# A change to a kernel

A Trainium2 kernel in raw Bass. Each change is traced through the code before it is run; then its result is given, and at the end why.

## The inputs

From the reference program:

~~~python
D_MODEL = 1024
BATCH = 1
SEQ = 512
DEPTH = 1
DEC_BATCH = 8
DEC_SEQ = 8
PAST_LEN = 1024
PAGE_SIZE = 128
HEAD_DIM = 64
MIX_WIDTH = D_MODEL
GROUP_WIDTH = MIX_WIDTH // 4
N_GROUP_HEADS = GROUP_WIDTH // HEAD_DIM
H_RWKV = N_GROUP_HEADS
H_FOX = N_GROUP_HEADS
H_MOBA = N_GROUP_HEADS
H_SB = N_GROUP_HEADS
H_ATT = H_FOX + H_MOBA + H_SB
RWKV_DECAY_RANK = 64
RWKV_A_RANK = 64
RWKV_GATE_RANK = 128
N_RWKV_COLS = 3 * GROUP_WIDTH + RWKV_DECAY_RANK + RWKV_A_RANK + RWKV_GATE_RANK
N_IN = N_RWKV_COLS + 3 * H_ATT * HEAD_DIM + H_FOX
D_FF = 4 * D_MODEL
MOBA_BLOCK = 256
MOBA_TOPK = 3
Q_BLOCK = 128
MOBA_Q_BLOCK = 64
RMS_EPS = 1e-6
RWKV_GN_EPS = 64e-5
RWKV_DECAY_OFFSET = 0.5
FORGET_BIAS = 3.0
POOL_NUM = 5
POOL_DEN = 4
kernel_name = 'hybrid_rwkv7_fox_moba_stickbreaking_step'
~~~

The reference program's inputs, by name, type and shape:

~~~text
x_prompt: float32 [1, 512, 1024]
x_sample: float32 [8, 8, 1024]
cache_kv: float32 [1, 80, 128, 2, 12, 64]
cache_logf: float32 [1, 80, 128, 4]
state_wkv: float32 [1, 8, 4, 64, 64]
state_shift: float32 [1, 8, 1024]
page_table: int32 [8, 8]
attn_norm: float32 [1, 1024]
w_in: float32 [1, 1024, 3332]
rwkv_mu: float32 [1, 1024]
rwkv_w0: float32 [1, 256]
rwkv_w_up: float32 [1, 64, 256]
rwkv_a0: float32 [1, 256]
rwkv_a_up: float32 [1, 64, 256]
rwkv_g_up: float32 [1, 128, 256]
rwkv_k_k: float32 [1, 256]
rwkv_k_a: float32 [1, 256]
rwkv_r_k: float32 [1, 4, 64]
rwkv_gn_w: float32 [1, 256]
rwkv_gn_b: float32 [1, 256]
q_norm: float32 [1, 8, 64]
k_norm: float32 [1, 8, 64]
b_forget: float32 [1, 4]
w_out: float32 [1, 1024, 1024]
mlp_norm: float32 [1, 1024]
w_mlp_up: float32 [1, 1024, 4096]
w_mlp_down: float32 [1, 4096, 1024]
~~~

## The kernel

This version passes the check below. Parts that the changes do not touch are left out, as marked.

~~~python
from contextlib import ExitStack
import numpy as np
import concourse.bass as bass
from concourse import mybir
F32 = mybir.dt.float32
I32 = mybir.dt.int32
F32R = mybir.dt.float32r
ALU = mybir.AluOpType
ACT = mybir.ActivationFunctionType
AX = mybir.AxisListType
D = 1024
SEQ, DB, DT = 512, 8, 8
NS = DB * DT
T = SEQ + NS
# ... lines 15 to 38 left out
K_ID, K_ONE, K_CAU, K_STR, K_ID64 = 0, 128, 256, 384, 512
K_IOTA = 576
N_CST = 580
# ... lines 42 to 49 left out
def constants():
    p = np.arange(128)
    cst = np.zeros((128, N_CST), np.float32)
    cst[:, K_ID:K_ID + 128] = np.eye(128)
    cst[:, K_ONE:K_ONE + 128] = (p[:, None] // 64 == p[None, :] // 64)
    cst[:, K_CAU:K_CAU + 128] = np.where(p[None, :] <= p[:, None], 0, NEG)
    cst[:, K_STR:K_STR + 128] = np.where(p[None, :] < p[:, None], 0, NEG)
    q = p % 64
    t = np.arange(64)
    cst[:, K_ID64:K_ID64 + 64] = (q[:, None] == t[None, :])
# ... lines 60 to 86 left out
    cst[:, K_IOTA:K_IOTA + 4] = np.arange(1, 5)
    return cst, rc, sc, pcst
def build(nc, d, o):
    ctx = ExitStack()
    with ctx:
# ... lines 92 to 95 left out
        cst = sb("cst", [128, N_CST])
# ... lines 97 to 108 left out
        with ExitStack() as before:
            W, HM, QK, AR = (before.enter_context(nc.sbuf_tensor(n, shape, F32)) for n, shape in (
# ... lines 111 to 123 left out
        U = sb("U", [128, 16, T], F32R)
# ... lines 125 to 127 left out
        PS = ctx.enter_context(nc.psum_tensor("PS", [128, 8 * 512], F32))
        ident = cst[:, K_ID:K_ID + 128]
        ones_head = cst[:, K_ONE:K_ONE + 128]
# ... lines 131 to 145 left out
        xin = ARf[:, 2 * D:7 * D].rearrange("p (t c) -> p t c", t=5)
# ... lines 147 to 152 left out
        xs = ARf[:, 16 * T:16 * T + 5 * D].rearrange("p (t c) -> p t c", t=5)
# ... lines 154 to 160 left out
        rstd = small[:, 5:10]
# ... lines 162 to 238 left out
        in_const = sem("in_const")
        in_cst = sem("in_cst")
# ... lines 241 to 258 left out
        xs_ready = sem("xs_ready")
# ... lines 260 to 537 left out
        AFTER = {n: [("L", L_AT.index(n))] for n in L_AT}
        ORDER = []
        for n in range(A_FROM):
            ORDER += [("R", n)] + AFTER.get(n, [])
        PLAN = """
            As0 R23 R24 R25 Ap0 Ay0 As1 R26 R27 Ap1 R28 R29 Ay1 As2 R30 R31 R32 R33 R34 R35 R36 R37 R38 Ap2 Ay2 R39
            R40 As3 R41 R42 Ap3 R43 R44 Ay3 R45 R46 As4 R47 R48 Ap4 R49 Ay4 As5 R50 R51 R52 R53 R54 R55 R56 R57 Ap5
            R58 R59 R60 R61 R62 R63 R64 Ay5 As6 R65 Ap6 Ay6 As7 B0 R66 Ap7 R67 R68 B1 Ay7 R69 R70 As8 R71 R72 Ap8
            Ay8 As9 R73 R74 G0 G1 Ap9 G2 K0 G3 K1 G4 Ay9 K2 As10 K3 Ap10 Ay10 K4 As11 K5 Ap11 K6 Ay11 K7 As12 K8
            Ap12 K9 K10 K11 Ay12 K12 K13 As13 K14 Ap13 K15 Ay13 As14 K16 K17 K18 Ap14 K19 Ay14 K20 K21 K22 As15 K23
            K24 N0 S0 Ap15 Ay15 P0 M0 As16 K25 Ap16 K26 Q0 K27 Ay16 X0 K28 X1 K29 As17 K30 Ap17 Ay17 K31 As18 X2 K32
            K33 Ap18 K34 Ay18 K35 K36 As19 V0 K37 K38 V1 Ap19 K39 Ay19 K40 As20 K41 V2 V3 Ap20 Ay20 K42 As21 V4 K43
            Ap21 K44 V5 Ay21 K45 K46 As22 V6 K47 N1 Ap22 V7 Ay22 S1 As23 V8 Ap23 V9 Ay23 P1 As24 Ap24 F0 O0 T0 M1 X3
            Ay24 As25 Q1 Ap25 O1 X4 X5 Ay25 O2 V10 O3 V11 V12 V13 V14 V15 V16 V17 V18 V19 F1 T1
        """
        KINDS = [t.rstrip("0123456789") for t in PLAN.split()]
        ORDER += [(kind, int(t[len(kind):])) for kind, t in zip(KINDS, PLAN.split())]
        TURNED_EARLY = [next(i for what, i in ORDER[ORDER.index(("N", n)):] if what == "Ap") for n in range(NB_G)]
        PAGES = [(ORDER.index(("K", 3 * s)), "K", s) for s in range(NB_G * NPG)]
        PAGES += [(ORDER.index(("V", g * (NJ + 1) + p + 1)), "V", g * NPG + p) for g in range(NB_G) for p in range(NPG)]
        PAGES = [(kind, s) for at, kind, s in sorted(PAGES)]
        SPARE = {("V", NPG + 4): 4, ("V", NPG + 5): 5, ("V", NPG + 6): 6}
        RING = [x for x in PAGES if x not in SPARE]
        def page_slot(kind, s):
            return SPARE[kind, s] if (kind, s) in SPARE else RING.index((kind, s)) % 4
        def page_home(kind, s):
            return ring4[page_slot(kind, s)]
        def page_wait(eng, kind, s):
            at = page_slot(kind, s)
            same = [x for x in PAGES[:PAGES.index((kind, s)) + 1] if page_slot(*x) == at]
            eng.wait_ge(in_page[at], 64 * len(same))
        def load_pages(eng, kind, s):
            at = page_slot(kind, s)
            g, p = divmod(s, NPG)
            homes = [page_at(eng, (NG_B * g + bb) * NPG + p) for bb in range(NG_B)]
            if at == 4:
                eng.wait_ge(spt_ps, NJ)
            elif at > 4:
                eng.wait_ge(s_ps, NU)
                eng.wait_ge(zn_ps, 2)
            elif RING.index((kind, s)) >= 4:
                was, before = RING[RING.index((kind, s)) - 4]
                if was == "K":
                    eng.wait_ge(kt_ps, 6 * (before + 1))
                else:
                    eng.wait_ge(spv_ps, NJ * (before // NPG) + before % NPG + 1)
            for bb in range(NG_B):
                src = d["cache_kv"][0, homes[bb], :, int(kind == "V"), :, :]
                eng.dma_start(ring4[at][:, bb, :], src.rearrange("n t h c -> (n t) (h c)")).then_inc(in_page[at], 64 // NG_B)
        def load_forgets(eng, first, landed):
            for n in range(first, DB * NPG, 2):
                b, p = divmod(n, NPG)
                eng.dma_start(Call[4 * b:4 * b + 4, p * PAGE:(p + 1) * PAGE],
                              d["logf_t"][page_at(eng, n), :, :].rearrange("n h t -> (n h) t")).then_inc(landed, 16)
        def unit_of(u):
            s, x = divmod(u, 3)
            g, p = divmod(s, NPG)
            return s, g, p, x
        block = ctx.enter_context(nc.Block())
        @block.sync
        def _(sp):
# ... lines 599 to 605 stand in the diff
                    sp.wait_ge(*piece_used(i - 2))
                c0, cols = P_COLS[i]
                sp.dma_start(piece_raw(i), w_in[:, :, c0:c0 + cols]).then_inc(in_w[i % 2], 16)
            def load_mlp(q):
                if q >= 4 and quad_of(q - 2) is not None:
                    sp.wait_ge(s_lo, N_T + 4 * quad_of(q - 2) + 3)
                elif q >= 4:
                    sp.wait_ge(w_hi, split_at(q - 2))
                    sp.wait_ge(w_lo, split_at(q - 2))
                    r, i = divmod(q - 2, 8)
                    if i >= 4:
                        n, g = divmod(i - 4, 2)
                        sp.wait_ge(*((y_ps, 10 * r + 5 * n + 1) if g else (dn_used, 4 * r + 2 * n + 1)))
                landed = in_up[q] if q < 2 else in_raw[q % 2]
                sp.dma_start(mlp_place(Wraw, q), mlp[q]).then_inc(landed, 16)
            for n in range(3):
# ... lines 622 to 627 stand in the diff
            sp.wait_ge(xT_ps, 5)
            sp.dma_start(lora[:, 0:256], d["lora_wa"]).then_inc(in_lora, 16)
            sp.dma_start(lora[:, 256:512], d["rwkv_g_up"][0]).then_inc(in_lora, 16)
            sp.dma_start(knorm, d["k_norm"].rearrange("l h d -> l (h d)").to_broadcast([128, 512])).then_inc(in_kn, 16)
            for i in range(2, 9):
                load_piece(i)
            sp.wait_ge(qkv_ps, 30)
            sp.dma_start(rc[:, RC_KEPT:], d["rc"][:, RC_KEPT:]).then_inc(in_rc, 16)
            sp.dma_start(Wf[:, prompt_c:prompt_c + N_PC], d["pcst"]).then_inc(in_pc, 16)
            sp.dma_start(X4[:, 0:1024], d["s0"]).then_inc(in_s0, 16)
            sp.wait_ge(cT_ready, 1)
            sp.dma_start(sums_out, cT).then_inc(cT_out, 16)
            sp.wait_ge(cT_out, 16)
            for h in range(4):
                sp.dma_start(cb[:, h, :], sums_out[h:h + 1, :].to_broadcast([128, SEQ])).then_inc(in_cb, 16)
            sp.wait_ge(in_const, 16 * 2)
            load_forgets(sp, 0, in_lf)
            sp.wait_ge(c_ps, AT["U", 1] + 1)
            load_pages(sp, "K", 0)
            sp.wait_ge(masked_ready, 2)
            sp.dma_start(rc[:, 0:N_SC], d["sc"]).then_inc(in_sc, 16)
            sp.wait_ge(c_ps, AT["Y", 1] + 1)
            load_pages(sp, *PAGES[2])
            sp.wait_ge(c_ps, AT["SS", 1] + 1)
            load_pages(sp, "K", 1)
            sp.wait_ge(rw_done, 1)
            for kind, s in PAGES[3:-1]:
                load_pages(sp, kind, s)
            sp.wait_ge(pv_ps, NU)
            sp.dma_start(four(out_raw[1]), w_out_piece(1)).then_inc(in_wo[1], 16)
            load_pages(sp, *PAGES[-1])
            sp.wait_ge(spt_ps, NB_G * NJ)
            for i in range(2, 4):
                sp.dma_start(four(out_raw[i]), w_out_piece(i)).then_inc(in_wo[i], 16)
            sp.wait_ge(stored, 16 * 12)
            sp.wait_ge(yt_ps, NB_G)
            for t in OUT_TILES:
                sp.dma_start(x2[0:TILES[t][1], t, :], xrows(t)).then_inc(in_resid, 16)
            for q in range(2):
                load_mlp(q)
            sp.wait_ge(o_ps, 10)
            for q in range(2, NM):
                load_mlp(q)
            for i, (t0, nr) in enumerate(TILES):
                sp.wait_ge(y_ready, 10 * NR - 4 + i)
                sp.dma_start(orows("y", i, 0, D), x2[0:nr, i, :]).then_inc(y_stored, 16)
            sp.wait_ge(y_stored, 16 * 5)
            sp.wait_ge(stored, 16 * (5 + 5 + 2))
            sp.wait_ge(k_out, 16 * 5)
            sp.wait_ge(k_out1, 16 * 5)
            sp.wait_ge(shift_out, 16 * 2)
        @block.gpsimd
        def _(pool):
            pool.wait_ge(shift_ev, 1)
            pool.dma_start(o["shift_prompt"], shift_sb[0:1, :]).then_inc(shift_out, 16)
            pool.dma_start(o["shift_sample"], shift_sb[1:9, :]).then_inc(shift_out, 16)
            for g in (2, 3):
                pool.wait_ge(qk_normed, 5 * (g + 1))
                for i, (t0, nr) in enumerate(TILES):
                    c0 = (g - 2) * QC
                    pool.dma_start(orows("kv", i, c0, c0 + QC), ring[0:nr, g % 2, i, :]).then_inc((k_out, k_out1)[g - 2], 16)
            pool.wait_ge(qkv_ps, 30)
            pool.wait_ge(in_const, 16 * 2)
            load_forgets(pool, 1, in_lfp)
            pool.wait_ge(qkv_ev, 30)
            for i, (t0, nr) in enumerate(TILES):
                pool.dma_start(orows("kv", i, AW, 2 * AW).rearrange("n (h c) -> n h c", h=2),
                               ring[0:nr, :, i, :]).then_inc(stored, 16)
            pool.wait_ge(logf_ready, 1)
            for i, (t0, nr) in enumerate(TILES):
                pool.dma_start(orows("logf", i, 0, 4), logf[0:nr, 4 * i:4 * i + 4]).then_inc(stored, 16)
            pool.wait_ge(rw_done, 1)
            pool.dma_start(o["wkv_prompt"], X4[:, 3648:3776]).then_inc(stored, 16)
            pool.dma_start(o["wkv_sample"], X4[:, 0:1024]).then_inc(stored, 16)
            pool.wait_ge(zn_ps, 2)
            pool.wait_ge(zn_ev, 2)
            pool.dma_start(four(out_raw[0]), w_out_piece(0)).then_inc(in_wo[0], 16)
        @block.tensor
        def _(pe):
            mm, turn = nc.tensor.matmul, nc.tensor.transpose
            pe.wait_ge(in_cst, 16)
            def turn_row(i):
                t0, nr = TILES[i]
                pe.wait_ge(xs_ready, i + 1)
                if i >= 2:
# ... lines 713 to 723 stand in the diff
                mm(out, lH, rL, start=False, stop=False, skip_group_check=skip)
                return mm(out, lL, rH, start=False, stop=stop, skip_group_check=skip)
            def normed(k, t):
                return HR[:, k, t], hL[k // 6][:, k % 6, t]
            def tile(g, t):
                n, i = N_AT[g, t], g + 3
                t0, nr = TILES[t]
                if n >= 4:
                    pe.wait_ge(qkv_ev, n - 3)
                if n == 2:
                    pe.wait_ge(p_ready, 8)
                bank = (n % 4) * 512
                if t == 4:
                    piece_wait(pe, i)
                elif t == 0:
                    pe.wait_ge(g_hi, 3 + i)
                    pe.wait_ge(g_lo, 3 + i)
                for k in range(KT):
                    if t < 4:
                        last = mm3(PS[:, bank:bank + QW[g]], normed(k, slice(t0, t0 + nr)),
                                   (piece_hi(i)[:, k, :], piece_lo(i)[:, k, :]), k == 0, k == KT - 1)
                        continue
                    for rows, c0, c1 in ((slice(0, NS), 0, QH), (slice(64, 64 + NS), QH, QW[g])):
                        last = mm(PS[rows, bank:bank + c1 - c0], hs[k // 6][:, k % 6, :], piece_raw(i)[:, k, c0:c1],
                                  start=(k == 0), stop=(k == KT - 1), skip_group_check=True)
                last.then_inc(qkv_ps, 1)
            def mixed_half(m, a):
                i, c = m // 3, slice((m % 3) * 128, (m % 3 + 1) * 128)
                if m < 3 or m % 3 == 0:
                    pe.wait_ge(g_hi, m + 1 if m < 3 else 3 + i)
                    pe.wait_ge(g_lo, m + 1 if m < 3 else 3 + i)
                if m >= 3:
                    pe.wait_ge(p_ready, m - 2)
                out = pair((m + 1) % 3 + 1)
                for k in range(KT):
                    last = mm3(out[:, a, :], (piece_hi(i)[:, k, c], piece_lo(i)[:, k, c]),
                               normed(k, slice(a * 288, (a + 1) * 288)), k == 0, k == KT - 1)
                return last
            pe.wait_ge(hT_ready, 3)
            mixed_half(0, 0)
            turn_row(4)
            mixed_half(1, 0)
            pe.wait_ge(hT_ready, 5)
            mixed_half(0, 1).then_inc(p_ps, 1)
            mixed_half(1, 1).then_inc(p_ps, 1)
            for m in range(2, 8):
                if m == 7:
                    tile(0, 4)
                mixed_half(m, 0)
                mixed_half(m, 1).then_inc(p_ps, 1)
            def turn_qk(g, tiles):
                for t in tiles:
                    t0, nr = TILES[t]
                    r = g * 5 + t
                    pe.wait_ge(qk_normed, r + 1)
                    if r >= 4:
                        pe.wait_ge(tr_ev, r - 3)
                    base = (4 + r % 4) * 512
                    for j in range(3):
                        last = turn(PS[:, base + j * 128:base + j * 128 + nr],
                                    ring[0:nr, g % 2, t, j * 128:(j + 1) * 128], ident[0:nr, 0:nr])
                    last.then_inc(tr_ps, 1)
            def head_sums(j0, slot_n):
                for a in range(2):
                    j = j0 + a
                    if j >= 2:
                        pe.wait_ge(hs_ev, j - 1)
                    src = slot(slot_n)[:, a, :]
                    for hf in range(2):
                        last = mm(pair(2 + j % 2)[:, hf, :], ones_head, src[:, hf * 288:(hf + 1) * 288], start=True, stop=True)
                    last.then_inc(hs_ps, 1)
            def lora_products(a):
                if a == 0:
                    pe.wait_ge(lact, 2)
                    pe.wait_ge(in_lora, 32)
                    pe.wait_ge(shift_ev, 1)
                else:
                    pe.wait_ge(lora_ev, 2 * a)
                for hf in range(2):
                    cols = slice(hf * 288, (hf + 1) * 288)
                    if a == 2:
                        for j in range(2):
                            last = mm(pair(2 + j)[:, hf, :], lora[:, 256 + j * 128:256 + (j + 1) * 128], xm[:, 7, cols],
                                      start=True, stop=True)
                        continue
                    for i, rows in enumerate((slice(0, 64), slice(64, 128))):
                        last = mm(pair(2 + i)[:, hf, :], lora[rows, a * 128:(a + 1) * 128], xm[rows, 6, cols],
                                  start=True, stop=True)
                last.then_inc(lora_ps, 1)
            tile(0, 0)
            pe.wait_ge(p_ready, 8)
            for m in range(8):
                last = turn(PS[0:9, 2048 + m * 128:2048 + (m + 1) * 128], pT[:, m, SEQ - 1:T:DT], ident)
            last.then_inc(shift_ps, 1)
            tile(0, 1)
            tile(1, 4)
            for a, x in enumerate(((0, 2), (0, 3), (1, 0))):
                lora_products(a)
                tile(*x)
            tile(1, 1)
            pe.wait_ge(lora_ev, 6)
            turn_qk(0, range(4))
            tile(1, 2)
            turn_qk(0, [4])
            tile(2, 4)
            tile(1, 3)
            tile(2, 0)
            pe.wait_ge(kksq_ready, 1)
            pe.wait_ge(tr_ev, 5)
            head_sums(0, 12)
            tile(2, 1)
            pe.wait_ge(bonus_in, 1)
            head_sums(2, 13)
            tile(2, 2)
            pe.wait_ge(hs_ev, 4)
            turn_qk(1, range(4))
            tile(3, 4)
            turn_qk(1, [4])
            tile(2, 3)
            for g in (3, 4):
                for t in range(3):
                    tile(g, t)
                turn_qk(g - 1, range(4))
                tile(g + 1, 4)
                turn_qk(g - 1, [4])
                tile(g, 3)
            for t in range(4):
                tile(5, t)
            pe.wait_ge(ops_ready, 1)
            pe.wait_ge(qkv_ev, 30)
            def begin(kind, a, *after):
                n = AT[kind, a]
                need = max([AT[x, a] + 1 for x in after] + ([n - 1] if n >= 2 else []), default=0)
                evacuated(pe, need)
                return (n % 2) * 1024
            def per_chunk(base, a, A, B, chunks=range(NCH), start=True, stop=True):
                for c in chunks:
                    for h in (slice(0, 64), slice(64, 128)):
                        last = mm(PS[h, base + c * CH:base + (c + 1) * CH], chunked(A)[h, a, c, :],
                                  B(h, a, c) if callable(B) else chunked(B)[h, a, c, :], start=start, stop=stop)
                return last
            def eye(h, a, c):
                return cst[h, K_ID:K_ID + 128][:, h]
            def rwkv_products():
                for kind, A, B in (("LT", 8, 1), ("L", 1, 8), ("ArbT", 8, 4), ("LkT", 3, 1), ("ArkT", 3, 4),
                                   ("Vt", 6, eye), ("KQt", 1, eye), ("BEt", 9, eye), ("KEt", 5, eye)):
                    for a in range(2):
                        base = begin(kind, a)
                        per_chunk(base, a, A, B).then_inc(c_ps, 1)
                        yield
                for lev in range(5):
                    for a in range(2):
                        base = begin(f"W{lev}", a, "L" if lev == 0 else f"dX{lev - 1}", "KEt")
                        pe.wait_ge(ltm_ready, 2 * lev + a + 1)
                        per_chunk(base, a, 3, 2).then_inc(c_ps, 1)
                        yield
                    if lev < 4:
                        for a in range(2):
                            base = begin(f"dX{lev}", a, f"W{lev}")
                            per_chunk(base, a, 8, 5).then_inc(c_ps, 1)
                            yield
                    for a in range(2):
                        base = begin(f"dXT{lev}", a, f"W{lev}")
                        per_chunk(base, a, 5, 8).then_inc(c_ps, 1)
                        yield
                for kind, A, B, after in (("T1", 7, 14, ()), ("HT", 15, 8, ("dXT4",)), ("H", 8, 15, ()), ("G", 8, 9, ("T1",))):
                    for a in range(2):
                        base = begin(kind, a, *after)
                        per_chunk(base, a, A, B).then_inc(c_ps, 1)
                        yield
                for a in range(2):
                    base = begin("MT", a, "H")
                    per_chunk(base, a, 1, 17, range(8)).then_inc(c_ps, 1)
                    yield
                for a in range(2):
                    base = begin("N", a, "G")
                    for c in range(8):
                        per_chunk(base, a, 18, 14, [c], stop=False)
                        last = per_chunk(base, a, 17, 19, [c], start=False)
# ... lines 903 to 905 left out
                for c in range(1, 8):
                    n = AT[f"seq{c}", 0]
                    evacuated(pe, n)
                    for a in range(2):
                        for h in (slice(0, 64), slice(64, 128)):
                            last = mm(PS[h, (n % 2) * 1024 + a * 64:(n % 2) * 1024 + (a + 1) * 64],
                                      chunked(2)[h, a, c, :], chunked(5)[h, a, c, :], start=True, stop=True)
                    last.then_inc(c_ps, 1)
                    mm(PS[:, 512:768], ident, cst[:, 0:256], start=True, stop=True)
# ... lines 915 to 917 left out
                for a in range(2):
                    base = begin("U", a)
                    evacuated(pe, AT["seq7", 0] + 1)
                    per_chunk(base, a, 0, 5, range(1, 8))
                    for h in (slice(0, 64), slice(64, 128)):
                        for b in range(DB):
                            last = mm(PS[h, base + 8 * CH:base + 9 * CH], hexp[h, a, b, :], S0[h, a, b, :],
# ... lines 925 to 927 left out
                for a in range(2):
                    base = begin("Y", a, "U")
                    for c in range(NCH):
                        per_chunk(base, a, 9, 11, [c], stop=False)
                        if 1 <= c < 8:
                            per_chunk(base, a, 5, 4, [c], start=False, stop=False)
                        if c == 8:
                            for h in (slice(0, 64), slice(64, 128)):
                                for b in range(DB):
                                    c0 = SEQ + b * DT
                                    mm(PS[h, base + c0:base + c0 + DT], S0[h, a, b, :], slot(4)[h, a, c0:c0 + DT],
                                       start=False, stop=False, skip_group_check=True)
                        last = per_chunk(base, a, 14, 12, [c], start=False)
# ... lines 941 to 943 left out
                for a in range(2):
                    base = begin("SS", a)
                    for h in (slice(0, 64), slice(64, 128)):
                        mm(PS[h, base:base + 512], chunked(17)[h, a, 8, :], uexp[h, a, :, :], start=True, stop=False)
                        last = mm(PS[h, base:base + 512], chunked(18)[h, a, 8, :], hexp[h, a, :, :], start=False, stop=True)
                    last.then_inc(c_ps, 1)
                    yield
                for kind, src, after in (("GM", 6, "Y"), ("GV", 14, "GM")):
                    for a in range(2):
                        begin(kind, a, after)
                        out = pair(AT[kind, a] % 2)
                        for hf in range(2):
                            last = mm(out[:, hf, :], ones_head, slot(src)[:, a, hf * 288:(hf + 1) * 288], start=True, stop=True)
                        last.then_inc(c_ps, 1)
                        yield
            def log_sums(n):
                if n == 1:
                    pe.wait_ge(tr_ev, 20)
                    pe.wait_ge(logf_ready, 1)
                    for i in range(4):
                        turn(PS[0:4, 2048 + i * 128:2048 + (i + 1) * 128], logf[:, 4 * i:4 * i + 4], ident)
                    pe.wait_ge(lfx_ready, 1)
                    mm(PS[0:32, 2560:2560 + NS], lfx, ident[0:NS, 0:NS], start=True, stop=True).then_inc(lt_ps, 1)
            def scores(u):
# ... lines 968 to 976 left out
                for h in range(2):
                    rows = slice(64 * h, 64 * h + 64)
                    last = mm(PS[:, (4 + h) * 512:(4 + h) * 512 + nk], qT[rows, j, qt * 128:(qt + 1) * 128],
                              kT[rows, j, 0:nk], start=True, stop=True)
                last.then_inc(s_ps, 1)
            def turn_p(u):
# ... lines 983 to 992 left out
                for h in range(2):
                    for k in range(qt + 1):
                        last = turn(PS[:, (bank + h) * 512 + k * 128:(bank + h) * 512 + (k + 1) * 128],
                                    Pp[:, u % NP_, h, k * 128:(k + 1) * 128], ident)
                    last.then_inc(pt_ps, 1)
            def times_v(u):
                qt, j = UNITS[u]
                pe.wait_ge(pt_ev, 2 * (u + 1))
                for k in range(qt + 1):
                    for h in range(2):
                        last = mm(PS[64 * h:64 * h + 64, turned_at(u) * 512:turned_at(u) * 512 + 128], V(k, (2 * j + h) * HD, HD),
                                  PTp[:, h, k * 128:(k + 1) * 128], start=(k == 0), stop=(k == qt))
                last.then_inc(pv_ps, 1)
            def turn_keys(u):
# ... lines 1007 to 1009 left out
                for m in (2 * u, 2 * u + 1):
                    if m >= 2:
                        pe.wait_ge(kt_ev, m - 1)
                    for bb in range(NG_B):
                        last = turn(PS[:, (m % 2) * 512 + bb * 128:(m % 2) * 512 + (bb + 1) * 128],
                                    page_home("K", s)[:, bb, (m % 6) * 128:(m % 6 + 1) * 128], ident)
# ... lines 1016 to 1018 left out
            def forget(g, k0, n):
                mm(z_part(0, n), rc[0:32, S_HB + 128 * g:S_HB + 128 * (g + 1)], Call[:, k0:k0 + n], start=True, stop=False)
            def score_keys(u):
# ... lines 1022 to 1029 left out
                for k in range(2):
                    for bb in range(NG_B):
                        last = mm(z_part(x)[32 * bb:32 * bb + 32], qbd[:, 2 * x + k, NG_B * g + bb, :],
# ... lines 1033 to 1035 left out
            def score_new(g):
                for x in range(3):
# ... lines 1038 to 1041 left out
                    for k in range(2):
                        last = mm(z_part(x, NS), qbd[:, 2 * x + k, NG_B * g:NG_B * (g + 1), :], kT[:, 2 * x + k, SEQ:T],
                                  start=(k == 0 and x > 0), stop=(k == 1))
                last.then_inc(zn_ps, 1)
            def turn_probs(g, j):
# ... lines 1047 to 1052 left out
                for x in range(3):
                    last = turn(PS[0:nk, 3 * 512 + x * 128:3 * 512 + (x + 1) * 128], Z[g][x][:, j * 128:j * 128 + nk], ident)
                last.then_inc(spt_ps, 1)
            def times_values(g, j):
# ... lines 1057 to 1067 left out
                for x in range(3):
                    for bb in range(NG_B):
                        rows = slice(32 * bb, 32 * bb + 32)
                        cols = [(x * 256, 256)] if j < NPG or x != 1 else [(256, 128), (384, 128)]
                        for c0, cn in cols:
                            v = page_home("V", s)[:, bb, c0:c0 + cn] if j < NPG else V(4, c0, cn)[0:NS]
                            last = mm(PS[rows, 6 * 512 + c0:6 * 512 + c0 + cn],
# ... lines 1075 to 1077 left out
            def turn_result(g):
                pe.wait_ge(ys_ready, 3 * g + 3)
                for i in range(6):
                    last = turn(PS[:, 6 * 512 + i * 128:6 * 512 + (i + 1) * 128], Ys[:, i * 128:(i + 1) * 128], ident)
                last.then_inc(yt_ps, 1)
            def sample_output(g, ks):
                bank = o_bank(0, g)
                for kt in ks:
# ... lines 1086 to 1088 left out
                    for half, rows in enumerate((slice(0, NS), slice(64, 64 + NS))):
                        last = mm(PS[rows, bank * 512:bank * 512 + 256], mixT[:, kt, SEQ:T],
# ... lines 1091 to 1094 left out
            def early_output(t):
# ... lines 1096 to 1102 left out
                for k in range(4):
                    last = mm(PS[:, bank * 512:(bank + 1) * 512], mixT[:, k, t0:t0 + nr], four(out_raw[0])[:, k, :],
# ... lines 1105 to 1167 left out
            def turn_normed(p):
# ... lines 1169 to 1174 left out
                for k in range(KT):
                    last = turn(PS[:, h2_at(p, k):h2_at(p, k) + nr], xs[0:nr, i, k * 128:(k + 1) * 128], ident[0:nr, 0:nr])
# ... lines 1177 to 1187 left out
            def up_part(f, a):
# ... lines 1189 to 1194 left out
                for k in range(KT):
                    mm(out, wH[:, k, c], h2H[:, k, t], start=(k == 0), stop=False)
                    mm(out, wH[:, k, c], h2L[:, k, t], start=False, stop=False)
                pe.wait_ge(w_lo, q + 1)
                for k in range(KT):
                    last = mm(out, wL[:, k, c], h2H[:, k, t], start=False, stop=(k == KT - 1))
# ... lines 1201 to 1227 left out
            def quad(i):
                r, j = i // 4 + 1, i % 4
                X, Z, Y, B = (quad_bank(i, n) for n in range(4))
# ... lines 1231 to 1268 left out
            def down(r):
                for n in range(2):
                    for g in range(2):
# ... lines 1272 to 1278 left out
                        for at, t in enumerate(token_order(r, n)):
# ... lines 1280 to 1291 left out
                            for k in range(4):
# ... lines 1293 to 1298 left out
                                for h, rows in enumerate((slice(0, NS), slice(64, 64 + NS))):
                                    last = mm(PS[rows, bank * 512:bank * 512 + 256], us[:, kt, :],
# ... lines 1301 to 1314 left out
        def _(act):
# ... lines 1316 to 1322 left out
            link(f(rstd, ssq, ACT.Sqrt, scale=1.0 / D, bias=eps))
            def row_deviation(i):
                t0, nr = TILES[i]
                act.wait_ge(in_x[i], 16)
                f(xs[0:nr, i, :], xin[0:nr, i, :], ACT.Square, accum_out=ssq[0:nr, i:i + 1]).then_inc(squares, 1)
                act.wait_ge(squares, i + 1)
                f(rstd[0:nr, i:i + 1], ssq[0:nr, i:i + 1], ACT.Sqrt, scale=1.0 / D, bias=eps[0:nr]).then_inc(std_ready, 1)
# ... lines 1330 to 1601 left out
            def square_rows(p):
# ... lines 1603 to 1605 left out
                f(xs[0:nr, i, :], x2[0:nr, i, :], ACT.Square, accum_out=ssq[0:nr, i:i + 1]).then_inc(x2_ssq, 1)
                act.wait_ge(x2_ssq, p + 1)
                f(rstd[:, i:i + 1], ssq[:, i:i + 1], ACT.Sqrt, scale=1.0 / D, bias=eps).then_inc(x2_std, 1)
# ... lines 1609 to 1667 left out
                    act.wait_ge(u_lo, n - 1)
                square_u(n, relu[:, n % 2, :], uf[:, n % 2, :], us[:, n, :])
                if n % 2:
                    split_hi(n // 2 + 2)
                if n >= 4:
                    act.wait_ge(s_sum, n - 3)
                    src = t_block(Tf, (6, 5, 6, 7)[n - 4])
                    f(t_block(TF, n - 4), src, ACT.Copy).then_inc(s_hi, 1)
            split_hi(6)
            split_hi(7)
            form_hi(0, 0)
            form_hi(0, 1)
            for r in range(1, NR):
                for j in range(4):
                    i = 4 * (r - 1) + j
                    if j == 0:
                        form_hi(i, 2)
                    form_hi(i, 3)
                    if j:
                        relu_crossed(i - 1)
                        square_quad(i - 1, 1)
                    copy_p1(i)
                    if j:
                        square_quad(i - 1, 0)
                    if j < 3:
                        form_hi(i + 1, 0)
                        form_hi(i + 1, 1)
                    else:
                        split_hi(8 * r + 4)
                    relu_last(i)
                    relu_first(i)
                    if j < 3:
                        form_hi(i + 1, 2)
                relu_crossed(i)
                square_quad(i, 1)
                square_quad(i, 0)
                for at in range(5, 8):
                    split_hi(8 * r + at)
                if r < NR - 1:
                    form_hi(i + 1, 0)
                    form_hi(i + 1, 1)
        @block.vector
        def _(dve):
            steps = [0]
            def link(ins):
                steps[0] += 1
                ins.then_inc(v_step, 1)
                dve.wait_ge(v_step, steps[0])
            tt, ts, stt = nc.vector.tensor_tensor, nc.vector.tensor_scalar, nc.vector.scalar_tensor_tensor
            copy, red, recip = nc.vector.tensor_copy, nc.vector.tensor_reduce, nc.vector.reciprocal
            ttr = nc.vector.tensor_tensor_reduce
            MUL, ADD, SUB, MAX, MIN = ALU.mult, ALU.add, ALU.subtract, ALU.max, ALU.min
            def col(c):
                return prm[:, c:c + 1]
            link(nc.vector.memset(small[:, 0:128], 0.0))
            link(nc.vector.memset(small[:, 16:52], 1.0))
            link(nc.vector.memset(small[:, 264:300], 1.0))
            link(nc.vector.memset(eps, RMS_EPS))
            link(nc.vector.memset(onec, 1.0))
            nc.vector.memset(gneps, GN_EPS).then_inc(init, 1)
            def scale_input(i):
# ... lines 1729 to 1735 stand in the diff
                dve.wait_ge(xT_ps, i + 1)
                if i >= 2:
                    dve.wait_ge(hT_ready, i - 1)
                tt(hf[:, i % 2, :, 0:nr], PS[:, base:base + 1024].rearrange("p (k t) -> p k t", k=8)[:, :, 0:nr],
                   prm[:, C_AN:C_AN + 8].unsqueeze(2).to_broadcast([128, 8, nr]), MUL).then_inc(h_f, 1)
            def rows_low(i):
                t0, nr = TILES[i]
                dve.wait_ge(h_hi, i + 1)
                for n, k in enumerate((slice(0, 6), slice(6, 8))):
                    ins = tt(hL[n][:, :, t0:t0 + nr], hf[:, i % 2, k, 0:nr], HR[:, k, t0:t0 + nr].bitcast(F32), SUB)
                ins.then_inc(hT_ready, 1)
            def piece_low(i):
                dve.wait_ge(g_hi, 3 + i)
                if i >= 3:
                    dve.wait_ge(qkv_ps, N_AT[i - 3, 4] + 1)
                tt(piece_lo(i), piece_raw(i), piece_hi(i).bitcast(F32), SUB).then_inc(g_lo, 1)
            def first_low(n):
                dve.wait_ge(g_hi, n + 1)
# ... lines 1754 to 1759 stand in the diff
                    take_turned(i - 1)
                if i >= 2:
                    rows_low(i - 2)
            first_low(0)
            rows_low(2)
            scale_input(4)
            first_low(1)
            take_turned(3)
            take_turned(4)
            rows_low(3)
            rows_low(4)
            first_low(2)
            piece_low(1)
            dve.wait_ge(in_const, 16 * 2)
            ts(omka, prm[:, C_KA:C_KA + 2], -1.0, 1.0, MUL, ADD).then_inc(v_step, 1)
            steps[0] += 1
            link(ts(gq, prm[:, C_QN:C_QN + 6], HD ** -0.5, None, MUL))
            def mix(m):
                dve.wait_ge(p_ready, m + 1)
                x, p = xm[:, m, :], pT[:, m, :]
                xs4, ps4 = (z[:, SEQ:].rearrange("p (b t) -> p b t", t=DT) for z in (x, p))
                tt(x[:, 1:SEQ], p[:, 0:SEQ - 1], p[:, 1:SEQ], SUB).then_inc(v_step, 1)
                ts(x[:, 0:1], p[:, 0:1], -1.0, None, MUL).then_inc(v_step, 1)
                tt(xs4[:, :, 1:DT], ps4[:, :, 0:DT - 1], ps4[:, :, 1:DT], SUB).then_inc(v_step, 1)
                tt(xs4[:, :, 0:1], shift0[:, m, :].unsqueeze(2), ps4[:, :, 0:1], SUB).then_inc(v_step, 1)
                steps[0] += 4
                dve.wait_ge(v_step, steps[0])
                ins = stt(x, x, col(C_MU + m), p, MUL, ADD)
                if m == 7:
                    ins.then_inc(xm_ready, 1)
                else:
                    ins.then_inc(v_step, 1)
                    steps[0] += 1
            for m in range(5):
                mix(m)
            piece_low(2)
            mix(5)
            mix(6)
            piece_low(3)
            mix(7)
            dve.wait_ge(xm_ready, 1)
            dve.wait_ge(v_step, steps[0])
            dve.wait_ge(shift_ps, 1)
            copy(shift_sb, PS[0:9, 2048:3072]).then_inc(shift_ev, 1)
            link(nc.vector.memset(reset, 1.0))
            link(nc.vector.memset(reset[:, 0:SEQ:CH], 0.0))
            link(nc.vector.memset(reset[:, SEQ:T:DT], 0.0))
            def sums(g, t):
                nr = TILES[t][1]
                nh = (6, 2)[g % 2]
                if t == 4 and g >= 2:
                    dve.wait_ge(qstd_ready, g - 1)
                elif t < 4 and g >= 1:
                    dve.wait_ge(qstd_ready, g)
                r = R_AT[g, t]
                dve.wait_ge(sq_ready, r + 1)
                red(qss[0:nr, deviation_at(g, t), 0:nh], sqtmp[0:nr, r % 3, 0:nh * HD].rearrange("p (h c) -> p h c", c=HD),
                    AX.X, ADD).then_inc(sq_used, 1)
            def norm_scale(g):
                nh = (6, 2)[g % 2]
                dve.wait_ge(qstd_ready, g + 1)
                link(recip(qrs[:, g % 2:g % 2 + 5], qrs[:, g % 2:g % 2 + 5]))
                for t, (t0, nr) in enumerate(TILES):
                    x = ring[0:nr, g % 2, t, 0:nh * HD]
                    x3 = x.rearrange("p (h c) -> p h c", c=HD)
                    ins = tt(x3, x3, qrs[0:nr, deviation_at(g, t), 0:nh].unsqueeze(2).to_broadcast([nr, nh, HD]), MUL)
                    if g >= 2:
                        link(ins)
                        if g == 2 and t == 0:
                            dve.wait_ge(in_kn, 16)
                        ins = tt(x, x, knorm[0:nr, (g - 2) * QC:(g - 2) * QC + nh * HD], MUL)
                    ins.then_inc(qk_normed, 1)
            def take_qk(g, tiles):
                for t in tiles:
                    t0, nr = TILES[t]
                    r = g * 5 + t
                    dve.wait_ge(tr_ps, r + 1)
                    src = PS[:, (4 + r % 4) * 512:(4 + r % 4) * 512 + QC].rearrange("p (j t) -> p j t", j=3)[:, :, 0:nr]
# ... lines 1838 to 1853 left out
            link(ts(slot(8), slot(8), DECAY, None, MUL))
            for a in range(2):
                link(nc.vector.tensor_tensor_scan(slot(0)[:, a, :], reset, slot(8)[:, a, :], 0.0, MUL, ADD))
            for a in range(2):
                link(ts(slot(11)[:, a, :], slot(5)[:, a, :], col(C_KK + a), None, MUL))
# ... lines 1859 to 1866 left out
            for a in range(2):
                link(ts(slot(13)[:, a, :], slot(9)[:, a, :], col(C_KA + a), omka[:, a:a + 1], MUL, ADD))
            link(tt(slot(5), slot(5), slot(13), MUL))
            link(tt(slot(13), slot(4), slot(5), MUL))
            for a in range(2):
                ins = ts(slot(13)[:, a, :], slot(13)[:, a, :], col(C_RK + a), None, MUL)
# ... lines 1873 to 1876 left out
            for a in range(2):
# ... lines 1878 to 1880 left out
                ts(halves(slot(12)[:, a, :]), pair(2 + a), 1e-24, None, MAX).then_inc(hs_ev, 1)
# ... lines 1882 to 1923 left out
            def log_sums(n):
                if n == 0:
# ... lines 1926 to 1928 left out
                    ts(ftmp, logf, -1.0, SP_MAX, MUL, MIN).then_inc(logf_in, 1)
# ... lines 1930 to 1935 left out
                else:
                    dve.wait_ge(lt_ps, 1)
                    dve.wait_ge(in_s0, 16)
                    link(ts(cT, PS[0:4, 2048:2048 + SEQ], -1.0, None, MUL))
# ... lines 1940 to 1944 left out
            def causal(n, m):
                link(nc.vector.memset(cm[n][:, 0:384], 0.0))
                link(copy(cm[n][:, 384:512], cst[:, m:m + 128]))
# ... lines 1948 to 1956 left out
            id64 = cst[:, K_ID64:K_ID64 + 64].unsqueeze(1).to_broadcast([128, NCH, 64])
            def rwkv_steps():
# ... lines 1959 to 1998 left out
                for a in range(2):
                    if a == 0:
                        evacuated(dve, AT["G", 1] + 1)
                    link(tt(chunked(2)[:, a, 0:8], cst[:, K_ID64:K_ID64 + 64].unsqueeze(1).to_broadcast([128, 8, 64]),
# ... lines 2003 to 2050 left out
            def rwkv_end():
# ... lines 2052 to 2054 left out
                for a in range(2):
                    link(ts(slot(6)[:, a, :], slot(6)[:, a, :], col(C_GW + a), col(C_GB + a), MUL, ADD))
# ... lines 2057 to 2061 left out
            def front(u):
# ... lines 2063 to 2070 left out
                if j < 4:
                    if j == 0:
                        if qt == 0:
                            dve.wait_ge(in_cb, 16 * 4)
                        link(tt(cbm, cb[:, :, nk - 128:nk], cst[:, K_CAU:K_CAU + 128].unsqueeze(1).to_broadcast([128, 4, 128]), ADD))
# ... lines 2076 to 2088 left out
                    ts(nmax[:, c:c + 2], nmax[:, c:c + 2], -1.0, None, MUL).then_inc(a_in, 1)
                else:
# ... lines 2091 to 2094 left out
                    ts(T1p[:, :, 0:nk], x, SP_MAX, None, MIN).then_inc(a_in, 1)
            def mid(u):
# ... lines 2097 to 2105 left out
                ts(nmax[:, c:c + 2].unsqueeze(2), t1[:, :, nk - 1:nk], -1.0, None, MUL).then_inc(sb_in, 1)
            def scale_p(u):
# ... lines 2108 to 2111 left out
                for h in range(2):
                    x = Pp[:, u % NP_, h, 0:(qt + 1) * 128]
                    ins = ts(x, x, rinv[:, c + h:c + h + 1], None, MUL)
# ... lines 2115 to 2160 left out
            def top_scores(g):
# ... lines 2162 to 2166 left out
                ts(T1, zs, SP_MAX, None, MIN).then_inc(z_low, 1)
                red(zmax[:, 3 * g:3 * g + 1], page_max, AX.X, MAX, negate=True).then_inc(z_max, 1)
            def choose_blocks(g):
# ... lines 2170 to 2175 left out
                link(ts(gsel, gate, gmin[:, 0:1], None, ALU.is_equal))
                link(tt(gsel, gsel, cst[:, K_IOTA:K_IOTA + NBLK], MUL))
                link(red(gmin[:, 1:2], gsel, AX.X, MAX))
                link(ts(block_bias[:, 0:NBLK], gsel, gmin[:, 1:2], NEG, ALU.is_equal, MUL))
# ... lines 2180 to 2183 left out
                ts(block_bias, block_bias, zmax[:, 3 * g + 1:3 * g + 2], None, ADD).then_inc(z_max, 1)
            def stick_scores(g):
# ... lines 2186 to 2190 left out
                ts(zmax[:, 3 * g + 2:3 * g + 3], T1[:, KEYS - 1:KEYS], -1.0, None, MUL).then_inc(z_sb, 1)
# ... lines 2192 to 2287 left out
            def scale_rows(p):
# ... lines 2289 to 2291 left out
                link(recip(rstd[:, i:i + 1], rstd[:, i:i + 1]))
                ts(xs[0:nr, i, :], x2[0:nr, i, :], rstd[0:nr, i:i + 1], None, MUL).then_inc(x2s_ready, 1)
# ... lines 2294 to 2378 left out
            def partial_sums(i):
                r, j = i // 4 + 1, i % 4
                X, Z, Y, B = (PS[:, quad_bank(i, n) * 512:quad_bank(i, n) * 512 + 288] for n in range(4))
# ... lines 2382 to 2443 left out
def kernel(**inputs):
# ... lines 2445 to 2447 left out
    cst, rc, sc, pcst = constants()
# ... lines 2449 to 2462 left out
    arrays.update(cst=cst, rc=rc, sc=sc, pcst=pcst, prm=prm)
# ... lines 2464 to 2481 left out
~~~

## The check

Each version is built for the chip and then run in the instruction-level simulator with its race detector on. The run must end, and the outputs must be finite and agree with the reference within bounds. A version can fail by a data race, a semaphore race, a deadlock, NaN or inf, wrong values, a read of memory that it has not written, or a refusal by the build. The simulator fills memory that was never written with NaN and refuses most reads of bytes that still belong to an earlier tile.

## Change 1, to the kernel above

~~~diff
--- before.py
+++ after.py
@@ -599,7 +599,7 @@
             for i, (t0, nr) in enumerate(TILES):
                 sp.dma_start(xin[0:nr, i, :], xrows(i)).then_inc(in_x[i], 16)
                 if i == 0:
-                    sp.dma_start(cst[:, :], d["cst"]).then_inc(in_cst, 16)
+                    sp.dma_start(cst[:, 0:K_ONE], d["cst"][:, 0:K_ONE]).then_inc(in_cst, 16)
                     sp.dma_start(prm[:, :], d["prm"]).then_inc(in_prm, 16)
             def load_piece(i):
                 if i >= 2:
@@ -622,6 +622,7 @@
                 cols = slice(n * 128, (n + 1) * 128)
                 sp.dma_start(piece_raw(0)[:, :, cols], w_in[:, :, cols]).then_inc(in_wp[n], 16)
             load_piece(1)
+            sp.dma_start(cst[:, K_ONE:], d["cst"][:, K_ONE:]).then_inc(in_cst, 16)
             sp.dma_start(rc[:, 0:RC_KEPT], d["rc"][:, 0:RC_KEPT]).then_inc(in_rc, 16)
             sp.dma_start(small[:, 128:192], d["shift0"]).then_inc(in_const, 16)
             sp.dma_start(pt_sb[:, :], d["page_table"].rearrange("(o b) n -> o (b n)", o=1)).then_inc(in_const, 16)
@@ -713,11 +714,12 @@
                     pe.wait_ge(h_f, i - 1)
                 base = (i % 2) * 1024
                 for k in range(KT):
-                    last = turn(PS[:, base + k * 128:base + k * 128 + nr], xs[0:nr, i, k * 128:(k + 1) * 128],
-                                ident[0:nr, 0:nr])
+                    last = mm(PS[:, base + k * 128:base + k * 128 + nr], xin[0:nr, i, k * 128:(k + 1) * 128], xs[0:nr, i, 0:nr],
+                              start=True, stop=True)
                 last.then_inc(xT_ps, 1)
             for i in range(4):
                 turn_row(i)
+            pe.wait_ge(in_cst, 32)
             def mm3(out, lhs, rhs, start, stop, skip=False):
                 (lH, lL), (rH, rL) = lhs, rhs
                 mm(out, lH, rH, start=start, stop=False, skip_group_check=skip)
@@ -1729,7 +1731,7 @@
                 t0, nr = TILES[i]
                 dve.wait_ge(std_ready, i + 1)
                 link(recip(rstd[0:nr, i:i + 1], rstd[0:nr, i:i + 1]))
-                ts(xs[0:nr, i, :], xin[0:nr, i, :], rstd[0:nr, i:i + 1], None, MUL).then_inc(xs_ready, 1)
+                ts(xs[0:nr, i, 0:nr], ident[0:nr, 0:nr], rstd[0:nr, i:i + 1], None, MUL).then_inc(xs_ready, 1)
             def take_turned(i):
                 t0, nr = TILES[i]
                 base = (i % 2) * 1024
@@ -1754,6 +1756,7 @@
                 c = slice(n * 128, (n + 1) * 128)
                 tt(piece_lo(0)[:, :, c], piece_raw(0)[:, :, c], piece_hi(0)[:, :, c].bitcast(F32), SUB).then_inc(g_lo, 1)
             dve.wait_ge(in_prm, 16)
+            dve.wait_ge(in_cst, 16)
             for i in range(4):
                 scale_input(i)
                 if i:
~~~

### Trace

1. The hunks, in order.
 - SP start: the `cst` load shrinks to columns 0:128 (`K_ID`), still adding 16 to `in_cst`.
 - SP after `load_piece(1)`: a second load of columns 128:580, also adding 16 to `in_cst`.
 - PE `turn_row`: a transpose of `xs` becomes a matmul, stationary `xin[0:nr, i, k*128:...]`, moving `xs[0:nr, i, 0:nr]`, into PSUM columns `base + k*128`. After four rows there is a new `pe.wait_ge(in_cst, 32)`.
 - DVE `scale_input`: writes an nr by nr diagonal, `ident * rstd`, into `xs` instead of the scaled row.
 - DVE: a new `dve.wait_ge(in_cst, 16)` before `scale_input(0)`.

2. Does the new matmul compute the same thing? `out = lhsT.T @ rhs`, with lhsT of shape [nr, 128] and rhs diag of shape [nr, nr], gives [128, nr] with element (c, t) = xin[t, c] * rstd[t]. That is the transposed, scaled row. For tile 0 nr is 128; for tile 4 nr is 64, giving K=64 and 64 output columns. Each of the eight products lies inside one bank: with base 0, k = 0..3 fill bank 0 and k = 4..7 fill bank 1. Each is start and stop at once, so a `first_mm` that clears the bank's bits removes no partial sum. Values and shapes hold.

3. Is `xs` written in time and in order? ACT's `Square` fills `xs[0:nr, i, :]` and increments `squares`; ACT waits on that, takes the root and increments `std_ready`. DVE waits `std_ready, i + 1`, then writes the diagonal and increments `xs_ready`. PE waits `xs_ready, i + 1`. The diagonal covers columns 0:nr, exactly what PE reads, so the leftover squares are unread.

4. Is `xin` ready for PE, which did not read it before? `act.wait_ge(in_x[i], 16)` precedes Square, and the chain in_x, squares, std_ready, xs_ready reaches PE. The load is ordered. Later reuse of that region lies partly in lines left out; `take_turned(i)` waits `xT_ps`, which puts DVE behind the PE read.

5. Who reads the late columns of `cst`? On PE, `ones_head` is first read in `head_sums`, after `pe.wait_ge(in_cst, 32)`. That is the full total of both loads, so it is sound. On DVE, the printed reads of `K_CAU`, `K_IOTA` and `K_ID64` come long after `mix`, whose `p_ready` comes from products PE issues after that wait. The columns are covered.

6. What can satisfy the waits for 16? Two remain: PE's opening `pe.wait_ge(in_cst, 16)` and DVE's new `dve.wait_ge(in_cst, 16)`. Both mean "the identity has landed". Increments come from `cst[:, 0:K_ONE]` and from `cst[:, K_ONE:]`, 16 each. Before the change there was one load and 16 was its full count.

7. Does SP hold the second load until the first has landed? Between them SP issues the rest of the x tiles, `prm`, three `piece_raw(0)` loads and `load_piece(1)`. The only wait in `load_piece` is under `if i >= 2`, so with i = 1 it is skipped. Between the two loads SP waits neither on `in_cst` or `xs_ready` nor on any progress of PE or DVE. Both loads can be in flight together.

8. Does one queue order them anyway? The Trainium skill's DMA page says completion is not FIFO per issuing engine, and that two DMAs in flight sharing one semaphore can fill each other's count: each of 16 engines posts its own +1. For example, 12 increments from the first load plus 4 from the second reach 16 with four engines' identity partitions still missing. The wait at 16 can thus be met by different increments. Ten or so loads between them make this unlikely in time, but nothing orders it.

9. Do the other shared semaphores have this shape? `in_const` is waited at 16 * 2, `in_lora` at 32 and `in_cb` at 16 * 4, all full totals. `in_page` is waited at cumulative counts, with reloads gated on consumers. Only `in_cst` has a partial wait with both contributors in flight.

10. Weighing: the arithmetic, PSUM use and buffer order hold. The fault is the wait for 16 on `in_cst` with an unordered second +16. It does not depend on actual timing for a detector that checks order, and it comes at the start of the kernel. The forecast is a semaphore race.

Verdict before the run: it fails with a semaphore race (chance of passing: 11 in 100).

### Result

The version failed with a semaphore race.

~~~text
SemaphoreRace: SP (I-63) increments semaphore 101:in_cst from 16 to 32 and is not ordered after PE (I-3107)'s wait for it >= 16, which can be met by SP (I-53) (incremented it to 16) and also by this update: on hardware the wait may pass after either.
~~~

## Trying a fix

Steps 6 to 8 found this fault: I-53 is the load of `cst[:, 0:K_ONE]`, I-63 the load of `cst[:, K_ONE:]`, and I-3107 PE's opening wait. A repair must order I-63's increment after I-53's; an SP wait does so for PE and DVE together.

~~~diff
--- before.py
+++ after.py
@@ -623,4 +623,5 @@
                 sp.dma_start(piece_raw(0)[:, :, cols], w_in[:, :, cols]).then_inc(in_wp[n], 16)
             load_piece(1)
+            sp.wait_ge(in_cst, 16)
             sp.dma_start(cst[:, K_ONE:], d["cst"][:, K_ONE:]).then_inc(in_cst, 16)
             sp.dma_start(rc[:, 0:RC_KEPT], d["rc"][:, 0:RC_KEPT]).then_inc(in_rc, 16)
~~~

The second load is issued only after the first has added its full 16, so neither wait for 16 can be met by the later increment, and the totals stay at 16 and 32. No deadlock follows: the first load was issued earlier and waits for nothing. What remains is a hidden fault, such as a left-out writer over `xin` that is not ordered after PE's new read, or a left-out reader of the late `cst` columns. That seems the smaller likelihood. Chance of passing: 86 in 100.

The patched version passed the check.

The run confirms that the race is gone and no other fault shows, in the simulator only, as the patched version was not run on a chip. It cures the fault. "A repair must order I-63's increment after I-53's" is too strong: a semaphore of its own for the second load, waited at 16 in place of `pe.wait_ge(in_cst, 32)`, would separate the counts. The patch gives up overlap: SP holds that load and all its later ones until the identity has landed.

## Why change 1 failed

The rule is that an increment which a wait for at least a count did not count is safe when ordered after that wait, or after the increments that the wait counted. Before the change, one load of `cst` made 16 the full count.

By the Trainium skill's DMA page, two DMAs in flight on one semaphore can fill each other's count. With several loads issued in between, that is likely rare.

The trace in hindsight. Steps 6 to 8 decided it. The message confirms the pair of loads with PE's wait; DVE's wait is not named. Step 4 left later reuse of `xin` to left-out lines; the patched version keeps the same matmul on `xin` and passed, which settles that doubt for the simulator, along with the diagonal in step 2. It also keeps `pe.wait_ge(in_cst, 32)` where the change put it, so its pass bears out the cover of the late columns that step 5 describes. The 12 plus 4 split in step 8 is an illustration.

To carry over. When one DMA load is split in two, check whether both halves add to one semaphore while a wait still stands at the first half's count; unless the second is issued after every such wait has passed or after the first half's full count has arrived, either raise those waits to the full total of both loads, or give the second load another semaphore and wait there for that load's own full count.
